# A change to a kernel

A Trainium2 kernel in Tile. Each change is traced through the code before it is run; then its result is given, and at the end why.

## The inputs

From the reference program:

~~~python
D_MODEL = 2048
BATCH = 1
SEQ = 256
DEPTH = 1
GRID_W = 64
CTX_LEN = 256
DA_HEADS = 8
DA_DH = 64
DA_DV = 2 * DA_DH
GLA_HEADS = 4
GLA_DK = 128
GLA_DV = 256
GLA_RANK = 16
GLA_TAU = 16.0
GLA_CHUNK = 64
PEER_HEADS = 8
PEER_NKEYS = 128
PEER_NEXP = PEER_NKEYS * PEER_NKEYS
PEER_DQ = 256
PEER_TOPK = 16
PEER_TOK_BLOCK = 128
Q_BLOCK = 128
ROPE_BASE = 10000.0
EPS = 1e-6
DA_QK_W = DA_HEADS * 2 * DA_DH
DA_V_W = DA_HEADS * DA_DV
GLA_QK_W = GLA_HEADS * GLA_DK
GLA_V_W = GLA_HEADS * GLA_DV
IN_WIDTHS = (DA_QK_W, DA_QK_W, DA_V_W, GLA_QK_W, GLA_QK_W, GLA_V_W, GLA_V_W, 2 * GLA_RANK, D_MODEL, D_MODEL)
IN_W = sum(IN_WIDTHS)
kernel_name = 'hybrid_diffattn_gla_peer_dit_block'
_drawn_inputs = setup_inputs
def setup_inputs(seed: int = 0) -> dict:
    key = jax.random.key(seed)
    ks = list(jax.random.split(key, 32))
    nrm = lambda shape, s: jax.random.normal(ks.pop(), shape, jnp.float32) * s
    D = D_MODEL
    return {
        'x': nrm((BATCH, SEQ, D), 1.0),
        'c': nrm((BATCH, D), 1.0),
        'ctx': nrm((BATCH, CTX_LEN, D), 1.0),
        'c_ctx': nrm((D,), 1.0),
        'ada_w': nrm((DEPTH, D, 6 * D), 0.5 * D ** -0.5),
        'ada_b': nrm((DEPTH, 6 * D), 0.01),
        'norm1_g': 1.0 + nrm((DEPTH, D), 0.02),
        'norm2_g': 1.0 + nrm((DEPTH, D), 0.02),
        'w_in': nrm((DEPTH, D, IN_W), D ** -0.5),
        'da_qn_g': 1.0 + nrm((DEPTH, DA_DH), 0.02),
        'da_kn_g': 1.0 + nrm((DEPTH, DA_DH), 0.02),
        'da_lam_q1': nrm((DEPTH, DA_DH), 0.1),
        'da_lam_k1': nrm((DEPTH, DA_DH), 0.1),
        'da_lam_q2': nrm((DEPTH, DA_DH), 0.1),
        'da_lam_k2': nrm((DEPTH, DA_DH), 0.1),
        'da_subln_g': 1.0 + nrm((DEPTH, DA_DV), 0.02),
        'gla_w2_f': nrm((DEPTH, GLA_RANK, GLA_QK_W), GLA_RANK ** -0.5),
        'gla_b_f': nrm((DEPTH, GLA_QK_W), 0.1),
        'gla_w2_b': nrm((DEPTH, GLA_RANK, GLA_QK_W), GLA_RANK ** -0.5),
        'gla_b_b': nrm((DEPTH, GLA_QK_W), 0.1),
        'gla_norm_g': 1.0 + nrm((DEPTH, GLA_DV), 0.02),
        'w_br_a': nrm((DEPTH, DA_V_W, D), DA_V_W ** -0.5),
        'w_br_b': nrm((DEPTH, GLA_V_W, D), GLA_V_W ** -0.5),
        'w_out': nrm((DEPTH, D, D), D ** -0.5),
        'peer_wq': nrm((DEPTH, D, PEER_HEADS * PEER_DQ), D ** -0.5),
        'peer_keys': nrm((DEPTH, PEER_HEADS, 2, PEER_NKEYS, PEER_DQ // 2), (PEER_DQ // 2) ** -0.5),
        'peer_u': nrm((DEPTH, PEER_NEXP, D), D ** -0.5),
        'peer_v': nrm((DEPTH, PEER_NEXP, D), 1.0),
    }
def setup_inputs(seed=0):
    import zlib
    import numpy as np
    out = dict(_drawn_inputs(seed))
    spreads = {}
    factors = {'norm1_g': 4.56,
     'da_qn_g': 8.0,
     'da_kn_g': 8.0,
     'da_lam_q1': 8.0,
     'da_lam_k1': 7.496,
     'da_lam_q2': 200.0,
     'da_lam_k2': 4.628,
     'da_subln_g': 180.339,
     'gla_b_f': 5.594,
     'gla_b_b': 5.371,
     'gla_norm_g': 18.993,
     'norm2_g': 21.846}
    for name, (base, spread) in spreads.items():
        noise = np.random.default_rng([zlib.crc32(name.encode()), seed]).standard_normal(out[name].shape)
        drawn = base * np.exp(spread * noise) if base else spread * noise
        out[name] = __import__('jax').numpy.asarray(drawn.astype(out[name].dtype))
    for name, factor in factors.items():
        out[name] = (out[name] * factor).astype(out[name].dtype)
    return out
~~~

## The kernel

This version passes the check below. Parts that the changes do not touch are left out, as marked.

~~~python
from contextlib import ExitStack
import concourse.bass as bass
import concourse.tile as tile
from concourse import mybir
from concourse._compat import with_exitstack
F32 = mybir.dt.float32
F32R = mybir.dt.float32r
U32 = mybir.dt.uint32
AF = mybir.ActivationFunctionType
OP = mybir.AluOpType
AX = mybir.AxisListType
PSUM = bass.MemoryType.PSUM
DRAM = bass.MemoryType.DRAM
D = 2048
T = 256
KT = 16
EPS = 1e-6
FMAX = 3.0e38
NGA = 8
NADA1, NADA2 = 28, 51
G0, G1 = 14, 46
C_ID, C_IOTA, C_SEL, C_END0 = 0, 128, 256, 258
# ... lines 23 to 26 left out
class Stream:
    def __init__(self, nc, pool, blocks, nraw, nsplit, look, on_pool=(), whole=()):
        self.nc, self.pool, self.blocks, self.on_pool, self.whole = nc, pool, blocks, on_pool, whole
        self.nraw, self.nsplit, self.look = nraw, nsplit, look
        self.raw, self.parts = {}, {}
        self.i = self.d = self.s = 0
        self.pend = []
    def later(self, f):
        self.pend.append(f)
    def flush(self):
        while self.pend:
            self.pend.pop(0)()
    def load_to(self, n):
        while self.d < min(n, len(self.blocks)):
            r = self.pool.tile([128, 1024], F32, name="wraw", bufs=self.nraw)
            self.nc.sync.dma_start(r, self.blocks[self.d])
            self.raw[self.d] = r
            self.d += 1
    def split_to(self, n):
        nc = self.nc
        while self.s < min(n, len(self.blocks)):
            self.load_to(self.s + self.nraw)
            r = self.raw.pop(self.s)
            if self.s in self.whole:
                self.parts[self.s] = (r, None)
                self.s += 1
                continue
            hi = self.pool.tile([128, 1024], F32R, name="whi", bufs=self.nsplit)
            lo = self.pool.tile([128, 1024], F32R, name="wlo", bufs=self.nsplit)
            nc.scalar.activation(hi, r, AF.Copy)
            e = nc.gpsimd if self.s in self.on_pool else nc.vector
            e.tensor_tensor(lo, r, hi.bitcast(F32), OP.subtract)
            self.parts[self.s] = (hi, lo)
            self.s += 1
        self.load_to(self.s + self.nraw)
    def next(self):
        self.split_to(self.i + self.look)
        p = self.parts.pop(self.i)
        self.i += 1
        self.flush()
        return p
class Jobs:
    def __init__(self):
        self.lanes = {}
    def add(self, lane, gen, wait=1):
        self.lanes.setdefault(lane, []).append([wait, gen])
    def tick(self, n=1):
        for lane in list(self.lanes.values()):
            if lane:
                j = lane[0]
                j[0] -= n
                if j[0] <= 0:
                    try:
                        j[0] = next(j[1]) or 1
                    except StopIteration:
                        lane.pop(0)
    def limit(self, lane, n):
        while len(self.lanes.get(lane, ())) > n:
            self.tick()
    def drain(self):
        while any(self.lanes.values()):
            self.tick()
@with_exitstack
def block_kernel(ctx, tc, a, out, dbg=None):
    nc = tc.nc
    ctx.enter_context(tc.manual_schedule())
    V, S, G, PE = nc.vector, nc.scalar, nc.gpsimd, nc.tensor
    cst = ctx.enter_context(tc.tile_pool(name="cst", bufs=1))
    wpool = ctx.enter_context(tc.tile_pool(name="wpool", bufs=1))
    dram = ctx.enter_context(tc.tile_pool(name="dram", bufs=1, space=DRAM))
    wa, br = (lambda i: [a["w_a"][2 * i], a["w_a"][2 * i + 1]]), (lambda i: [a["w_br"][i]])
    blocks, on_pool = [], set()
    for i in range(49 + NGA):
# ... lines 100 to 111 left out
    W = Stream(nc, wpool, blocks, 3, 3, 2, on_pool)
    jobs = Jobs()
    ccols = cst.tile([128, 2, KT], F32)
    nc.sync.dma_start(ccols, a["ccols"])
    K0 = cst.tile([128, C_END0], F32)
    ident = K0[:, C_ID:C_ID + 128]
    eps = cst.tile([128, 1], F32)
    V.memset(eps, EPS)
    one = cst.tile([128, 1], F32)
    V.memset(one, 1.0)
    def rsqrt(pool, v, shape, name, ytag=None, ttag=None):
        y = pool.tile(shape, F32, name=name + "y", tag=ytag or name + "y", bufs=1)
        t = pool.tile(shape, F32, name=name + "t", tag=ttag or name + "t", bufs=1)
        S.activation(t, v, AF.Ln, bias=eps[:, 0:1])
        S.activation(y, t, AF.Exp, scale=-0.5)
        V.scalar_tensor_tensor(t, v, EPS, y, op0=OP.add, op1=OP.mult)
        V.scalar_tensor_tensor(t, t, -0.5, y, op0=OP.mult, op1=OP.mult)
        V.scalar_tensor_tensor(y, t, 1.5, y, op0=OP.add, op1=OP.mult)
        return y
    def explog():
        S.preload_act_table_set("natural_log_exp_and_others")
    def split(hi, lo, x):
        S.activation(hi, x, AF.Copy)
        V.tensor_tensor(lo, x, hi.bitcast(F32), OP.subtract)
    nlam = cst.tile([128, 1], F32)
    mid = ExitStack()
    hpool = mid.enter_context(tc.tile_pool(name="hpool", bufs=1))
    H = hpool.tile([128, 2, KT, 512], F32R)
    scd = dram.tile([16, 128], F32)
    P = hpool.tile([128, P_END], F32)
    gcols = hpool.tile([128, 64], F32)
    gpart = hpool.tile([128, 64, 2], F32)
    pst = ExitStack()
    ps = pst.enter_context(tc.tile_pool(name="ps1", bufs=1, space=PSUM))
    def sp(name):
        return ps.tile([128, 512], F32, name="sp", bufs=5)
    with ExitStack() as st:
        p0 = st.enter_context(tc.tile_pool(name="p0", bufs=1))
        whole = {i for i in range(64) if i % 8 in (2, 5)}
        crow = p0.tile([16, 128], F32, name="crow", tag="sq", bufs=2)
        nc.scalar.dma_start(crow, a["c_row"])
        A = Stream(nc, p0, [a["ada1"][i] for i in range(64)], 5, 4, 3, (), whole)
# ... lines 154 to 156 left out
        gs1 = p0.tile([128, KT, 2], F32)
        ada1 = p0.tile([128, 32, 2], F32)
        o2048 = p0.tile([128, 128], F32)
        G.memset(o2048, 1.0 / 2048)
        xs = p0.tile([128, KT, 512], F32)
        sc = p0.tile([128, 2, KT], F32)
        cm = p0.tile([128, KT, 128], F32R)
        G.memset(cm.bitcast(F32), 0.0)
        cf = p0.tile([128, KT, 4], F32)
# ... lines 166 to 177 left out
        tot = p0.tile([128, 512], F32)
        def cols_job(g):
# ... lines 180 to 183 left out
            yield 1
            c = slice(4 * g, 4 * g + 4)
            V.tensor_tensor(ada1[:, c], acols[:, c],
                            P[:, P_ADAB:P_ADAB + 32][:, c, None].to_broadcast([128, 4, 2]), OP.add)
            if g >= 4:
                k0 = 4 * g - 16
                V.scalar_tensor_tensor(gs1[:, k0:k0 + 4], ada1[:, c], 1.0,
                                       P[:, P_N1 + k0:P_N1 + k0 + 4][:, :, None].to_broadcast([128, 4, 2]),
                                       op0=OP.add, op1=OP.mult)
                jobs.add("h", h_job(k0), 1)
        def h_job(k0):
            while normed[0] < k0 + 4:
                yield 1
            for n in range(6):
                if n < 4:
                    k = k0 + n
                    for s, c0 in ((1, 0), (0, 256)):
                        V.tensor_scalar(xs[:, k, c0:c0 + 256], xs[:, k, c0:c0 + 256], gs1[:, k, s:s + 1],
                                        ada1[:, k, s:s + 1], op0=OP.mult, op1=OP.add)
                if 1 <= n < 5:
                    S.activation(H[:, 0, k0 + n - 1], xs[:, k0 + n - 1], AF.Copy)
                if n >= 2:
                    k = k0 + n - 2
                    V.tensor_tensor(H[:, 1, k], xs[:, k], H[:, 0, k].bitcast(F32), OP.subtract)
                yield 1
        def norm_job():
            for k in range(0, KT, 4):
                nc.sync.dma_start(xs[:, k:k + 4, 0:256], a["ctx_t"][:, k:k + 4])
                nc.sync.dma_start(xs[:, k:k + 4, 256:512], a["x_t"][:, k:k + 4])
                yield 1
            yield 2
            for k in range(KT):
                if k == 0:
                    S.activation(tot, xs[:, 0], AF.Square)
                else:
                    sq = p0.tile([128, 512], F32, name="sq", bufs=2)
# ... lines 220 to 225 left out
            yield 2
            for k in range(0, KT, 2):
                G.tensor_tensor(xs[:, k:k + 2], xs[:, k:k + 2],
                                rstd[:, None, :].to_broadcast([128, 2, 512]), OP.mult)
                normed[0] = k + 2
                yield 1
        def lam_job():
            lamv = p0.tile([128, 4, 64], F32, name="lamv", tag="sq", bufs=2)
            nc.sync.dma_start(lamv, a["lam"][None].to_broadcast([128, 4, 64]))
            yield 4
            lsum = p0.tile([128, 2], F32)
            for i in range(2):
                V.scalar_tensor_tensor(lamv[:, 2 * i], lamv[:, 2 * i], 1.0, lamv[:, 2 * i + 1],
                                       op0=OP.mult, op1=OP.mult, accum_out=lsum[:, i:i + 1])
            S.activation(lsum, lsum, AF.Exp)
            V.tensor_tensor(nlam, lsum[:, 1:2], lsum[:, 0:1], OP.subtract)
            V.tensor_scalar(nlam, nlam, -0.2, None, op0=OP.add)
            yield
        jobs.add("norm", norm_job(), 1)
        jobs.add("norm", lam_job(), 1)
        for g in (0, 4, 1, 5, 2, 6, 3, 7):
            acc = ps.tile([128, 512], F32, name="acc", bufs=3)
            for q in range(8):
                hi, lo = A.next()
                for j in range(2):
                    k = q * 2 + j
                    c = slice(j * 512, (j + 1) * 512)
                    if lo is None:
                        PE.matmul(acc[0:4], cf[:, k], hi[:, c], start=False, stop=(k == KT - 1))
                    else:
                        PE.matmul(acc, cm[:, k], hi[:, c], start=(k == 0), stop=False)
                        PE.matmul(acc, cm[:, k], lo[:, c], start=False, stop=(k == KT - 1))
                jobs.tick()
            rows[g] = p0.tile([4, 512], F32, name="rows", bufs=1)
# ... lines 260 to 270 left out
    ypool = yst.enter_context(tc.tile_pool(name="ypool", bufs=1))
    o256 = ypool.tile([128, 128], F32)
    V.memset(o256, 1.0 / 256)
    YA = ypool.tile([128, 2, 8, 256], F32R)
    glr = ypool.tile([32, 512], F32)
    in2 = ExitStack()
    handoff = yst.enter_context(tc.tile_pool(name="handoff", bufs=1))
    ade = []
    def ada2_job(apool, i0, i1, wait):
        for q in range(2):
            cb = apool.tile([128, 1024], F32, name="cb")
            nc.sync.dma_start(cb, scd.rearrange("a b -> (a b)")[None, q * 1024:(q + 1) * 1024].to_broadcast([128, 1024]))
            for i in range(i0, i1):
                r = apool.tile([128, 1024], F32, name="a2", bufs=3)
# ... lines 285 to 289 left out
            while ade:
                ada2_sum(*ade.pop(0))
                yield 1
        c = slice(i0, i1)
        V.tensor_tensor(gcols[:, c], gpart[:, c, 0], gpart[:, c, 1], OP.add)
        V.tensor_tensor(gcols[:, c], gcols[:, c], P[:, P_ADAB + 32:P_ADAB + 96][:, c], OP.add)
    def ada2_sum(cb, i, q, r):
        V.scalar_tensor_tensor(r, r, 1.0, cb, op0=OP.mult, op1=OP.mult, accum_out=gpart[:, i, q:q + 1])
    def product(c0, n, out_, rhs=None, nk=KT):
        acc = ps.tile([128, 512], F32, name="acc", bufs=3)
        for k in range(nk):
            if k % 8 == 0:
                hi, lo = W.next()
            h = hi[:, (k % 8) * 128:(k % 8) * 128 + 128]
            l = lo[:, (k % 8) * 128:(k % 8) * 128 + 128]
            src = H if rhs is None else rhs
            mh, ml = src[:, 0, k, c0:c0 + n], src[:, 1, k, c0:c0 + n]
            PE.matmul(acc[:, :n], h, mh, start=(k == 0), stop=False)
            PE.matmul(acc[:, :n], h, ml, start=False, stop=False)
            PE.matmul(acc[:, :n], l, mh, start=False, stop=(k == nk - 1))
            if (k + 1) % (1024 // n) == 0:
                jobs.tick()
        W.later(lambda: out_(acc))
    def da_values(pool, vt, vh, vl):
        p = sp("vt")
        for b in range(4):
            PE.transpose(p[:, b * 128:(b + 1) * 128], vt[:, b * 128:(b + 1) * 128], ident)
        yield 1
        S.activation(vh, p, AF.Copy)
        yield 1
        V.tensor_tensor(vl, p, vh.bitcast(F32), OP.subtract)
        yield
    def newton(t, v, y):
        V.scalar_tensor_tensor(t, v, EPS, y, op0=OP.add, op1=OP.mult)
        V.scalar_tensor_tensor(t, t, -0.5, y, op0=OP.mult, op1=OP.mult)
        V.scalar_tensor_tensor(y, t, 1.5, y, op0=OP.add, op1=OP.mult)
    def da_head(pool, j, tq, sq, sk, vh, vl):
# ... lines 327 to 333 left out
        rk = pool.tile([128, 512], F32, name="rk", tag="sk", bufs=2)
        tk_ = pool.tile([128, 512], F32, name="rkt", tag="sw", bufs=1)
        rq = pool.tile([128, 4], F32, name="rq", bufs=2)
        tq_ = pool.tile([128, 4], F32, name="rqt", bufs=2)
# ... lines 338 to 346 left out
        sw = pool.tile([128, 2, 256], F32, name="sw", bufs=1)
# ... lines 348 to 354 left out
        mx = pool.tile([128, 4], F32, name="mx", bufs=2)
        z = pool.tile([128, 4], F32, name="z", bufs=2)
        r = pool.tile([128, 4], F32, name="r", bufs=2)
        ah = pool.tile([128, 4, 256], F32R, name="ah", bufs=1)
        al = pool.tile([128, 4, 256], F32R, name="al", bufs=1)
        sc, pt = {}, {}
        def scores(b):
            for m in range(2):
                s = sc[b, m] = sp("s")
                PE.matmul(s, tq[m * 64:m * 64 + 64, 512 + b * 128:640 + b * 128],
                          tq[m * 64:m * 64 + 64, 0:512], start=True, stop=True)
        def maxima(b):
            for m in range(2):
                V.reduce_max(mx[:, 2 * b + m:2 * b + m + 1], sc[b, m], axis=AX.X)
            c = slice(2 * b, 2 * b + 2)
            V.scalar_tensor_tensor(mx[:, c], mx[:, c], -1.0, rq[:, c], op0=OP.mult, op1=OP.mult)
        def exps(b):
            pt[b] = pool.tile([128, 2, 512], F32, name="pt", bufs=2)
            for m in range(2):
                i = 2 * b + m
                S.activation(pt[b][:, m], sc[b, m], AF.Exp, bias=mx[:, i:i + 1], scale=rq[:, i:i + 1],
                             accum_out=z[:, i:i + 1])
        def combine(b):
            c, p = 2 * b, pt[b]
            V.reciprocal(r[:, c:c + 2], z[:, c:c + 2])
            V.tensor_tensor(r[:, c + 1:c + 2], r[:, c + 1:c + 2], nlam, OP.mult)
            V.tensor_scalar(p[:, 0], p[:, 0], r[:, c:c + 1], None, op0=OP.mult)
            V.scalar_tensor_tensor(p[:, 0], p[:, 1], r[:, c + 1:c + 2], p[:, 0], op0=OP.mult, op1=OP.add)
        def turn(b):
            p = sp("at")
            for k in range(4):
                PE.transpose(p[:, k * 128:(k + 1) * 128], pt[b][:, 0, k * 128:(k + 1) * 128], ident)
            return p.rearrange("p (k q) -> p k q", k=4)
# ... lines 388 to 399 left out
        exps(1)
        c0, c1 = slice(0, 128), slice(128, 256)
        S.activation(ah[:, :, c0], p0, AF.Copy)
        yield 1
# ... lines 404 to 413 left out
    def da_out(pool, j, ah, al, vh, vl):
        o = sp("o")[:, 0:256]
        for k in range(4):
            c = slice(k * 128, (k + 1) * 128)
            PE.matmul(o, vh[:, c], ah[:, k], start=(k == 0), stop=False)
            PE.matmul(o, vh[:, c], al[:, k], start=False, stop=False)
            PE.matmul(o, vl[:, c], ah[:, k], start=False, stop=(k == 3))
        yield 1
        so = pool.tile([128, 256], F32, name="so", bufs=1)
        S.activation(so, o, AF.Square)
        og = pool.tile([128, 256], F32, name="og", bufs=1)
# ... lines 425 to 427 left out
        PE.matmul(pm, o128, so, start=True, stop=True)
        yield 1
        y = pool.tile([128, 256], F32, name="oy", bufs=1)
        t = pool.tile([128, 256], F32, name="ot", bufs=1)
        v = pool.tile([128, 256], F32, name="ov", tag="so", bufs=1)
# ... lines 433 to 446 left out
    def da_units(pool, j):
        t = {}
        def v_out(acc):
            vt = ev.tile([128, 512], F32, name="vt", bufs=2)
            S.activation(vt, acc, AF.Copy)
            jobs.limit("db", 0)
            t["vh"] = pool.tile([128, 512], F32R, name="vh", bufs=2)
            t["vl"] = pool.tile([128, 512], F32R, name="vl", bufs=2)
            jobs.add("dv", da_values(pool, vt, t["vh"], t["vl"]), 1)
        def k_out(acc):
            jobs.limit("da", 1)
            t["tq"] = pool.tile([128, 768], F32, name="tq", bufs=2)
            t["sk"] = pool.tile([128, 512], F32, name="sk", bufs=2)
            S.activation(t["sk"], acc, AF.Square)
            S.activation(t["tq"][:, 0:512], acc, AF.Copy, scale=P[:, P_KG:P_KG + 1])
        def q_out(acc):
            t["sq"] = pool.tile([128, 256], F32, name="sq", bufs=2)
            S.activation(t["sq"], acc[:, 0:256], AF.Square)
            S.activation(t["tq"][:, 512:768], acc[:, 0:256], AF.Copy, scale=P[:, P_QG:P_QG + 1])
            jobs.add("da", da_head(pool, j, t["tq"], t["sq"], t["sk"], t["vh"], t["vl"]), 1)
        product(0, 512, v_out)
        product(0, 512, k_out)
        product(256, 256, q_out)
    def gla_head(pool, h, kt, qt, vts, gr):
        def big(name, tag):
            return pool.tile([128, 512], F32, name=name, tag=tag, bufs=2)
        vn = pool.tile([128, 4, 256], F32, name="vn", bufs=1)
        bcol = [P[:, c + h:c + h + 1] for c in (P_BF, P_BB)]
        z, e, la, bt, pv = {}, {}, {}, {}, {}
        def values(u):
            pv[u] = sp("vn")
            for b in range(4):
                PE.transpose(pv[u][:, b * 128:(b + 1) * 128], vts[u][:, b * 128:(b + 1) * 128], ident)
        def values_copy(u):
            S.activation(vn[:, :, u * 128:(u + 1) * 128], pv[u].rearrange("p (b v) -> p b v", b=4), AF.Copy)
        def gate_in(d):
            z[d] = sp("z")
            PE.matmul(z[d], w2[:, d, h * 128:(h + 1) * 128], glr, start=True, stop=True)
        def gate_exp(d):
            e[d] = big("e", "X")
            S.activation(e[d], z[d], AF.Abs, bias=bcol[d])
            S.activation(e[d], e[d], AF.Exp, scale=-1.0)
        def gate_min(d):
            la[d] = big("la", "Y")
            V.tensor_scalar(la[d], z[d], bcol[d], 0.0, op0=OP.add, op1=OP.min)
        def gate_ln(d):
            S.activation(e[d], e[d], AF.Ln, bias=one[:, 0:1])
        def gate_sum(d):
            V.tensor_tensor(la[d], la[d], e[d], OP.subtract)
            bt[d] = pool.tile([128, 512], F32, name="bt", bufs=2)
            r = slice(None, None, 1 if d == 0 else -1)
            V.tensor_tensor_scan(bt[d][:, r], KG[:, C_SMF:C_SMF + 512], la[d][:, r], 0.0, op0=OP.mult, op1=OP.add)
        qi, ki, ks, dec = {}, {}, {}, {}
        def decays(d):
            b3 = bt[d].rearrange("p (c t) -> p c t", c=8)
            last = b3[:, :, 63:64] if d == 0 else b3[:, :, 0:1]
            qi[d] = pool.tile([128, 256], F32, name="q_in", bufs=2)
            ki[d] = pool.tile([128, 256], F32, name="k_in", bufs=2)
            dec[d] = pool.tile([128, 8], F32, name="de", bufs=2)
            ks[d] = big("k_st", "X")
            S.activation(qi[d], bt[d][:, 256:512], AF.Exp, scale=1.0 / 16)
            S.activation(ki[d], bt[d][:, 256:512], AF.Exp, scale=-1.0 / 16)
            S.activation(dec[d][:, :, None], last, AF.Exp, scale=1.0 / 16)
            V.tensor_tensor(ks[d].rearrange("p (c t) -> p c t", c=8), last.to_broadcast([128, 8, 64]), b3,
                            OP.subtract)
        def state_exp(d):
            S.activation(ks[d], ks[d], AF.Exp, scale=1.0 / 16)
            V.tensor_tensor(qi[d], qi[d], qt, OP.mult)
            V.tensor_tensor(ki[d], ki[d], kt[:, 256:512], OP.mult)
        def state_in(d):
            V.tensor_tensor(ks[d], ks[d], kt, OP.mult)
        am = pool.tile([128, 2, 2, 128], F32, name="am", bufs=1)
        att = {}
        def inner(d):
            if d == 0:
                att[0] = sp("att").rearrange("p (d b i) -> p d b i", d=2, b=2)
            for b in range(2):
                c = slice(b * 128, (b + 1) * 128)
                PE.matmul(att[0][:, d, b], ki[d][:, c], qi[d][:, c], start=True, stop=True)
        def inner_mask():
            for d in range(2):
                m = KG[:, (C_MF, C_MB)[d]:(C_MF, C_MB)[d] + 128].bitcast(U32)
                V.copy_predicated(am[:, d], m[:, None, :].to_broadcast([128, 2, 128]), att[0][:, d])
            V.tensor_tensor(am[:, 0], am[:, 0], am[:, 1], OP.add)
        kn, pk = {}, {}
        def turn(d):
            pk[d] = sp("kn")
            for b in range(4):
                c = slice(b * 128, (b + 1) * 128)
                PE.transpose(pk[d][:, c], ks[d][:, c], ident)
        def turn_copy(d):
            kn[d] = big("kn", "Y")
            S.activation(kn[d], pk[d], AF.Copy)
        order = {0: list(range(8)), 1: [3, 2, 1, 0, 7, 6, 5, 4]}
        states, cur, pst_ = {0: {}, 1: {}}, {}, {}
        def state_mm(d, i0):
            p = pst_[d, i0] = [sp("st") for _ in range(2)]
            for i in range(i0, min(i0 + 4, 7)):
                b, r = divmod(order[d][i], 2)
                PE.matmul(p[r][:, b % 2 * 256:b % 2 * 256 + 256], kn[d][r * 64:r * 64 + 64, b * 128:(b + 1) * 128],
                          vn[r * 64:r * 64 + 64, b], start=True, stop=True)
        def state_up(d, i0, n):
            for i in range(i0, i0 + n):
# ... lines 550 to 555 left out
                new = pool.tile([128, 256], F32, name="S", bufs=10)
# ... lines 557 to 622 left out
        for u in range(2):
            for b in range(2):
                PE.matmul(o[:, u * 256 + b * 128:u * 256 + b * 128 + 128], vn[:, 2 + b, u * 128:(u + 1) * 128],
                          am[:, 0, b], start=first, stop=False, skip_group_check=True)
                first = False
            for d in range(2):
                for c in range(4):
                    PE.matmul(o[:, u * 256 + c * 64:u * 256 + c * 64 + 64],
                              states[d][4 + c][:, u * 128:(u + 1) * 128], qi[d][:, c * 64:c * 64 + 64],
                              start=False, stop=(d == 1 and c == 3), skip_group_check=True)
        yield 1
        so = big("gso", "X")
# ... lines 635 to 644 left out
        y = pool.tile([128, 256], F32, name="gry", tag="k_in", bufs=2)
        t = pool.tile([128, 256], F32, name="grt", tag="k_in", bufs=2)
        S.activation(t, pm, AF.Ln, bias=eps[:, 0:1])
        S.activation(y, t, AF.Exp, scale=-0.5)
        yield 1
        newton(t, pm, y)
        V.tensor_tensor(og, og, y[:, None, :].to_broadcast([128, 2, 256]), OP.mult)
        yield 1
        yh, yl = (YB[:, i, 2 * h:2 * h + 2] for i in range(2))
        S.activation(yh, og, AF.Copy)
        yield 1
        V.tensor_tensor(yl, og, yh.bitcast(F32), OP.subtract)
        yield
    def gla_units(h, start):
        t = {"v": []}
        def k_out(acc):
            t["k"] = ev.tile([128, 512], F32, name="kt", bufs=2)
            S.activation(t["k"], acc, AF.Copy)
        def v_out(acc):
            vt = ev.tile([128, 512], F32, name="vt", bufs=2)
            S.activation(vt, acc, AF.Copy)
            t["v"].append(vt)
        def q_out(acc):
            t["q"] = ev.tile([128, 256], F32, name="qt", bufs=2)
            S.activation(t["q"], acc[:, 0:256], AF.Copy, scale=128.0 ** -0.5)
            t["r"] = ev.tile([128, 2, 256], F32, name="gr", bufs=2)
        def r_out(u, acc):
            S.activation(t["r"][:, u], acc[:, 0:256], AF.Copy)
            if u:
                S.activation(t["r"], t["r"], AF.Silu)
                explog()
                start(h, t["k"], t["q"], t["v"], t["r"])
        product(0, 512, k_out)
        product(0, 512, v_out)
        product(0, 512, v_out)
        product(256, 256, q_out)
        product(256, 256, lambda acc: r_out(0, acc))
        product(256, 256, lambda acc: r_out(1, acc))
    explog()
    with tc.tile_pool(name="dapool", bufs=1) as pool:
        K = pool.tile([128, C_END], F32)
        nc.sync.dma_start(K, a["consts"])
        o128 = pool.tile([128, 128], F32)
        V.memset(o128, 1.0 / 128)
        sub8 = pool.tile([128, 1], F32)
        V.tensor_scalar(sub8, P[:, P_SUB:P_SUB + 1], 0.8, None, op0=OP.mult)
        jobs.add("ada", ada2_job(pool, 0, NADA1, (3,)), 1)
        product(0, 512, lambda acc: S.activation(glr, acc[0:32], AF.Copy))
        for j in range(8):
            da_units(pool, j)
        held = []
        gla_units(0, lambda *t: held.append(t))
        W.flush()
        jobs.drain()
    ypool2 = yst.enter_context(tc.tile_pool(name="ypool2", bufs=1))
    YB = ypool2.tile([128, 2, 8, 256], F32R)
    gpool = in2.enter_context(tc.tile_pool(name="gpool", bufs=1))
    KG = gpool.tile([128, C_END2], F32)
    nc.sync.dma_start(KG, a["consts2"])
    w2 = gpool.tile([32, 2, 512], F32)
    V.memset(w2, 0.0)
    nc.sync.dma_start(w2[0:16, 0, :], a["w2f"])
    nc.sync.dma_start(w2[16:32, 1, :], a["w2b"])
    def gla_start(*t):
        jobs.limit("gla", 0)
        jobs.add("gla", gla_head(gpool, *t))
    ag = ExitStack()
    apool = ag.enter_context(tc.tile_pool(name="apool", bufs=1, side="right"))
    jobs.add("ada", ada2_job(apool, NADA1, NADA2, (2,)), 1)
    gla_start(*held[0])
    for h in range(1, 4):
        gla_units(h, gla_start)
    jobs.limit("ada", 0)
    ag.close()
    gapool = yst.enter_context(tc.tile_pool(name="gapool", bufs=1, side="right"))
    GA = {}
    def gate(m):
        def out_(acc):
            GA[m] = gapool.tile([128, 256], F32, name="ga", bufs=NGA + 2)
            S.activation(GA[m], acc[:, 0:256], AF.Copy)
        product(256, 256, out_)
    for m in range(NGA):
        gate(m)
    jobs.drain()
    if dbg:
        dbg("YA", YA.bitcast(F32).rearrange("p a k t -> p (a k t)"))
        dbg("YB", YB.bitcast(F32).rearrange("p a k t -> p (a k t)"))
        dbg("gcols", gcols[:, 0:NADA2])
        if dbg.upto == 1:
            in2.close()
            pst.close()
            yst.close()
            mid.close()
            return
    in2.close()
    ap2 = ExitStack()
    jobs.add("ada", ada2_job(ap2.enter_context(tc.tile_pool(name="apool2", bufs=1)), NADA2, 64, (5,)))
    with tc.tile_pool(name="mpool", bufs=1) as pool:
        for m in range(16):
            if m + NGA < 16:
                gate(m + NGA)
            t = {}
            def a_out(acc, m=m, t=t):
                ga = GA.pop(m)
                S.activation(ga, ga, AF.Sigmoid)
                t["z"] = pool.tile([128, 256], F32, name="zt", bufs=2)
                V.tensor_tensor(t["z"], acc[:, 0:256], ga, OP.mult)
            def g_out(acc, t=t):
                t["g"] = pool.tile([128, 256], F32, name="gb", bufs=2)
                S.activation(t["g"], acc[:, 0:256], AF.Sigmoid)
            def b_out(acc, m=m, t=t):
                V.tensor_tensor(t["g"], acc[:, 0:256], t["g"], OP.mult)
                V.tensor_tensor(t["z"], t["z"], t["g"], OP.add)
                split(H[:, 0, m, 0:256], H[:, 1, m, 0:256], t["z"])
            product(0, 256, a_out, YA, 8)
            product(256, 256, g_out)
            product(0, 256, b_out, YB, 8)
        W.flush()
        jobs.drain()
    ap2.close()
    yst.close()
    x2d = dram.tile([128, KT, T], F32)
    tab = ctx.enter_context(tc.tile_pool(name="tab", bufs=1, side="right"))
    h2st = ExitStack()
    hp2 = h2st.enter_context(tc.tile_pool(name="hp2", bufs=1, side="right"))
    I1T = tab.tile([128, T], F32)
    I2T = tab.tile([128, T], F32)
    GT = tab.tile([128, T], F32)
    g2 = tab.tile([128, KT], F32)
    H2 = hp2.tile([128, 2, KT, T], F32R)
    V.tensor_copy(g2, gcols[:, 48:64])
    with tc.tile_pool(name="xpool", bufs=1) as pool:
        x2 = pool.tile([128, KT, T], F32)
        nc.scalar.dma_start(x2, a["x_t"])
        gs2 = pool.tile([128, KT], F32)
        V.scalar_tensor_tensor(gs2, gcols[:, 32:48], 1.0, P[:, P_N2:P_N2 + 16], op0=OP.add, op1=OP.mult)
        o2048 = pool.tile([128, 128], F32)
        V.memset(o2048, 1.0 / 2048)
        tot = pool.tile([128, T], F32)
        sq = {}
        def x_out(m, acc):
            V.scalar_tensor_tensor(x2[:, m], acc[:, 0:256], gcols[:, m:m + 1], x2[:, m], op0=OP.mult, op1=OP.add)
            if m == 0:
                S.activation(tot, x2[:, m], AF.Square)
            else:
                sq[m] = pool.tile([128, T], F32, name="sq", bufs=2)
                S.activation(sq[m], x2[:, m], AF.Square)
                if m < KT - 1:
                    G.tensor_tensor(tot, tot, sq[m], OP.add)
        explog()
        for m in range(KT):
            product(0, 256, lambda acc, m=m: x_out(m, acc))
        W.flush()
        W.split_to(W.i + 3)
        nc.scalar.dma_start(x2d, x2)
        ss = sp("ss")[:, 0:256]
        PE.matmul(ss, o2048, tot, start=True, stop=False)
        PE.matmul(ss, o2048, sq[KT - 1], start=False, stop=True)
        rs = rsqrt(pool, ss, [128, T], "n2")
        hs = {}
        for k in range(KT + 1):
            if k < KT:
                h = pool.tile([128, T], F32, name="hs", bufs=4)
                sh = gcols[:, 16 + k:17 + k]
                V.scalar_tensor_tensor(h, x2[:, k], gs2[:, k:k + 1], rs, op0=OP.mult, op1=OP.mult)
                if k % 2:
                    S.activation(h, h, AF.Identity, bias=sh)
                    S.activation(H2[:, 0, k], h, AF.Copy)
                    G.tensor_tensor(H2[:, 1, k], h, H2[:, 0, k].bitcast(F32), OP.subtract)
                else:
                    S.activation(H2[:, 0, k], h, AF.Identity, bias=sh)
                    hs[k] = h, sh
            if k - 1 in hs:
                h, sh = hs.pop(k - 1)
                V.scalar_tensor_tensor(H2[:, 1, k - 1], h, sh, H2[:, 0, k - 1].bitcast(F32),
                                       op0=OP.add, op1=OP.subtract)
    mid.close()
    if dbg:
        dbg("h2", H2.bitcast(F32).rearrange("p a k t -> p (a k t)"))
    NB = 32
    act_a = ctx.enter_context(tc.tile_pool(name="act_a", bufs=1))
    A0 = act_a.tile([128, 128 - NB, T], F32)
    tst = ExitStack()
    tk = tst.enter_context(tc.tile_pool(name="tk", bufs=1))
    keys = tk.tile([128, 16, 128], F32)
    nc.scalar.dma_start(keys, a["keys_t"])
    top = tk.tile([128, 2, 128], F32)
    I1 = tk.tile([128, 2, 128], F32)
    I2 = tk.tile([128, 2, 128], F32)
    io16 = K0[:, C_IOTA:C_IOTA + 16]
    def best16(vals, idx, x):
        V.max(vals[:, 0:8], x)
        V.max_index(idx[:, 0:8], vals[:, 0:8], x)
        V.match_replace(out=x, in_to_replace=vals[:, 0:8], in_values=x, imm_value=-FMAX)
        V.max(vals[:, 8:16], x)
        V.max_index(idx[:, 8:16], vals[:, 8:16], x)
    def score(h, q):
        p = sp("sc")
        for i in range(2):
            for b in range(2):
                PE.matmul(p[:, (2 * b + i) * 128:(2 * b + i) * 128 + 128], q[i][:, b * 128:(b + 1) * 128],
                          keys[:, 2 * h + i], start=True, stop=True)
        yield 1
        s = tk.tile([128, 4, 128], F32, name="s", bufs=6)
        S.activation(s.rearrange("p a k -> p (a k)"), p, AF.Copy)
        jobs.add("route", route(h, s), 1)
        yield
    def route(h, s):
        for b in range(2):
            v = tk.tile([128, 2, 16], F32, name="v", bufs=2)
            iu = tk.tile([128, 2, 16], U32, name="iu", bufs=2)
            il = tk.tile([128, 2, 16], F32, name="il", bufs=2)
            for i in range(2):
                best16(v[:, i], iu[:, i], s[:, 2 * b + i])
                yield 1
            V.tensor_copy(il, iu)
            cand = tk.tile([128, 16, 16], F32, name="cand", bufs=2)
            V.tensor_tensor(cand, v[:, 0][:, :, None].to_broadcast([128, 16, 16]),
                            v[:, 1][:, None, :].to_broadcast([128, 16, 16]), OP.add)
            tv = top[:, b, 16 * h:16 * h + 16]
            pos = tk.tile([128, 16], U32, name="pos", bufs=2)
            best16(tv, pos, cand.rearrange("p a b -> p (a b)"))
            yield 2
            pu = tk.tile([128, 2, 16], U32, name="pu", bufs=2)
            pf = tk.tile([128, 2, 16], F32, name="pf", bufs=2)
            V.tensor_scalar(pu[:, 0], pos, 4, None, op0=OP.logical_shift_right)
            V.tensor_scalar(pu[:, 1], pos, 15, None, op0=OP.bitwise_and)
            V.tensor_copy(pf, pu)
            for i, dst in ((0, I1), (1, I2)):
                oh = tk.tile([128, 16, 16], F32, name="oh", bufs=2)
                V.tensor_tensor(oh, pf[:, i][:, :, None].to_broadcast([128, 16, 16]),
                                io16[:, None, :].to_broadcast([128, 16, 16]), OP.is_equal)
                V.tensor_tensor(oh, oh, il[:, i][:, None, :].to_broadcast([128, 16, 16]), OP.mult)
                V.reduce_sum(dst[:, b, 16 * h:16 * h + 16], oh, axis=AX.X)
                yield 1
    def weigh():
        yield 2
        t4 = top.rearrange("p b (h k) -> p b h k", h=8)
        m = tk.tile([128, 2, 8], F32, name="m")
        V.tensor_copy(m[:, :, :, None], t4[:, :, :, 0:1])
        V.tensor_tensor(t4, t4, m[:, :, :, None].to_broadcast([128, 2, 8, 16]), OP.subtract)
        yield 2
        S.activation(top, top, AF.Exp)
        yield 2
        z = tk.tile([128, 2, 8], F32, name="z")
        V.reduce_sum(z, t4, axis=AX.X)
        V.reciprocal(z, z)
        V.tensor_tensor(t4, t4, z[:, :, :, None].to_broadcast([128, 2, 8, 16]), OP.mult)
        yield 3
        p = sp("tt")
        p2 = sp("tt")
        for b in range(2):
            PE.transpose(p[:, b * 128:(b + 1) * 128], I1[:, b], ident)
            PE.transpose(p[:, 256 + b * 128:256 + (b + 1) * 128], I2[:, b], ident)
            PE.transpose(p2[:, b * 128:(b + 1) * 128], top[:, b], ident)
        S.activation(I1T, p[:, 0:256], AF.Copy)
        S.activation(I2T, p[:, 256:512], AF.Copy)
        S.activation(GT, p2[:, 0:256], AF.Copy)
        yield
    for h in range(8):
        qs = []
        def q_out(acc, h=h, qs=qs):
            q = tk.tile([128, 256], F32, name="q", bufs=4)
            S.activation(q, acc[:, 0:256], AF.Copy)
            qs.append(q)
            if len(qs) == 2:
                jobs.limit("route", 4)
                jobs.add("score", score(h, qs))
        if h == 0:
            acc = [ps.tile([128, 512], F32, name="acc", bufs=3)[:, 0:256] for i in range(2)]
            for k0, units in ((0, (0, 1)), (8, (0,)), (8, (1,))):
                w = [(i, W.next()) for i in units]
                for k in range(8):
                    c = slice(k * 128, (k + 1) * 128)
                    for i, (hi, lo) in w:
                        PE.matmul(acc[i], hi[:, c], H2[:, 0, k0 + k], start=(k0 + k == 0), stop=False)
                        PE.matmul(acc[i], lo[:, c], H2[:, 0, k0 + k], start=False, stop=False)
                        PE.matmul(acc[i], hi[:, c], H2[:, 1, k0 + k], start=False, stop=(k0 + k == KT - 1))
            W.later(lambda acc=acc, q_out=q_out: [q_out(o) for o in acc])
        else:
            for i in range(2):
                product(0, 256, q_out, H2)
    W.flush()
    jobs.limit("score", 0)
    jobs.add("route", weigh())
    A1 = None
    pool = None
    park = dram.tile([(G1 - G0) // 2, 128, 512], F32)
    def act(i, n=1):
        t, j = (A0, i) if i < 128 - NB else (A1, i - 128 + NB)
        return t[:, j:j + n].rearrange("p a t -> p (a t)")
    def experts_in(i0, out_):
        acc = ps.tile([128, 512], F32, name="acc", bufs=3)
        for i in range(2):
            o = acc[:, i * 256:(i + 1) * 256]
            for k in range(KT):
                if k % 8 == 0:
                    hi, lo = W.next()
                c = slice((k % 8) * 128, (k % 8) * 128 + 128)
                PE.matmul(o, hi[:, c], H2[:, 0, k], start=(k == 0), stop=False)
                PE.matmul(o, hi[:, c], H2[:, 1, k], start=False, stop=False)
                PE.matmul(o, lo[:, c], H2[:, 0, k], start=False, stop=(k == KT - 1))
                if k % 4 == 3:
                    jobs.tick()
        W.later(lambda: out_(i0, acc))
    def out_first(i, acc):
        S.activation(act(i, 2), acc, AF.Gelu)
    def out_park(i, acc):
        t = pool.tile([128, 512], F32, name="gelu")
        S.activation(t, acc, AF.Gelu)
        nc.scalar.dma_start(park[(i - G0) // 2], t)
    def out_last(i, acc):
        t = pool.tile([128, 512], F32, name="gelu")
        S.activation(t, acc, AF.Gelu)
        V.tensor_tensor(act(i, 2), act(i, 2), t, OP.mult)
    def fetch():
        for j in range((G1 - G0) // 2):
            t = pool.tile([128, 512], F32, name="back")
            nc.sync.dma_start(t, park[j])
            yield 4
            V.tensor_tensor(act(G0 + 2 * j, 2), act(G0 + 2 * j, 2), t, OP.mult)
            yield 4
    iota = K0[:, C_IOTA:C_IOTA + 128]
    def gains(pool, n):
        oh1, oh2, gp = {}, {}, {}
        def marks1(t0):
            oh1[t0] = pool.tile([128, n, 128], F32, name="oh1", bufs=3)
            V.tensor_tensor(oh1[t0], iota[:, None, :].to_broadcast([128, n, 128]),
                            I1T[:, t0:t0 + n][:, :, None].to_broadcast([128, n, 128]), OP.is_equal)
        def marks2(t0):
            oh2[t0] = pool.tile([128, n, 128], F32, name="oh2", bufs=2)
            for t in range(n):
                G.tensor_scalar(oh2[t0][:, t], iota, I2T[:, t0 + t:t0 + t + 1], None, op0=OP.is_equal)
                S.activation(oh1[t0][:, t], oh1[t0][:, t], AF.Copy, scale=GT[:, t0 + t:t0 + t + 1])
        def join(t0):
            o1, o2 = oh1.pop(t0), oh2.pop(t0)
            p = gp[t0] = sp("G")[:, 0:n * 128].rearrange("p (t i) -> p t i", t=n)
            for t in range(n):
                PE.matmul(p[:, t], o2[:, t], o1[:, t], start=True, stop=True)
        def apply(t0):
            p = gp.pop(t0)
            v = A0[:, 0:G0, t0:t0 + n].rearrange("p i t -> p t i")
            V.tensor_tensor(v, v, p[:, :, 0:G0], OP.mult)
            for t, n0, n1 in ((A0, G0, 128 - NB), (A1, 128 - NB, 128)):
                v = t[:, max(n0 - 128 + NB, 0) if t is A1 else n0:n1 if t is A0 else NB, t0:t0 + n]
                V.tensor_copy(v.rearrange("p i t -> p t i"), p[:, :, n0:n1])
        for m in range(T // n + 3):
            for f, lag in ((marks1, 0), (apply, 3), (join, 2), (marks2, 1)):
                if 0 <= m - lag < T // n:
                    f((m - lag) * n)
            yield 1
    for i in range(0, G0, 2):
        experts_in(i, out_first)
    W.flush()
    jobs.drain()
    tst.close()
    act_b = ctx.enter_context(tc.tile_pool(name="act_b", bufs=1))
    A1 = act_b.tile([128, NB, T], F32)
    with tc.tile_pool(name="gpool", bufs=1, side="right") as pool:
        jobs.add("gains", gains(pool, 2))
        for i in range(G0, G1, 2):
            experts_in(i, out_park)
        W.flush()
        jobs.drain()
    with tc.tile_pool(name="lpool", bufs=1, side="right") as pool:
        jobs.add("fetch", fetch())
        for i in range(G1, 128, 2):
            experts_in(i, out_last)
        W.flush()
    h2st.close()
    pst.close()
    ps = ctx.enter_context(tc.tile_pool(name="ps2", bufs=1, space=PSUM))
    pool = ctx.enter_context(tc.tile_pool(name="vpool", bufs=1, side="right"))
    banks = [ps.tile([128, 512], F32, name=f"y{n}") for n in range(8)]
    acc = [b[:, c:c + 256] for b in banks for c in (0, 256)]
    x2 = pool.tile([128, KT, T], F32)
    nc.scalar.dma_start(x2, x2d)
    parts = {}
    def part(i):
        hi = pool.tile([128, T], F32R, name="ahi", bufs=3)
        lo = pool.tile([128, T], F32R, name="alo", bufs=3)
        split(hi, lo, act(i))
        parts[i] = (hi, lo)
    part(0)
    for i in range(128):
        if i + 1 < 128:
            part(i + 1)
        ah, al = parts.pop(i)
        for q in range(2):
            hi, lo = W.next()
            for m in range(8 * q, 8 * q + 8):
                c = slice((m % 8) * 128, (m % 8) * 128 + 128)
                for n, (w, m_) in enumerate(((hi, ah), (hi, al), (lo, ah))):
                    PE.matmul(acc[m], w[:, c], m_, start=(i == 0 and n == 0 and m % 2 == 0),
                              stop=(i == 127 and n == 2), skip_group_check=True)
                if i == 127 and m % 2:
                    for o in (m - 1, m):
                        y = pool.tile([128, T], F32, name="y", bufs=4)
                        V.scalar_tensor_tensor(y, acc[o], g2[:, o:o + 1], x2[:, o], op0=OP.mult, op1=OP.add)
                        nc.sync.dma_start(out[o], y)
def layout(i):
    import numpy as np
    A = {k: np.asarray(v) for k, v in i.items()}
    c = np.ascontiguousarray
    def ktiles(w):
        n = w.shape[1] // 128
        return w.reshape(-1, 8, 128, n, 128).transpose(3, 0, 2, 1, 4).reshape(n, -1, 128, 1024)
    def cols(v):
        return v.reshape(-1, 128).T
    r = {}
    ada = A["ada_w"][0]
    r["ada1"] = c(ada[:, :4096].reshape(8, 2, 128, 2, 4, 512).transpose(4, 3, 0, 2, 1, 5).reshape(64, 128, 1024))
    r["ada2"] = c(ada[:, 4096:].T.reshape(64, 128, 2048))
    w = A["w_in"][0]
    at, offs = 0, {}
    for nme, n in (("dq", 1024), ("dk", 1024), ("dv", 1024), ("gq", 512), ("gk", 512), ("gv", 1024),
                   ("gr", 1024), ("glr", 32), ("ga", 2048), ("gb", 2048)):
        offs[nme] = at
        at += n
    starts = [offs["glr"]]
    for j in range(8):
        starts += [offs[n] + 128 * j for n in ("dv", "dk", "dq")]
    for h in range(4):
        starts += [offs["gk"] + 128 * h, offs["gv"] + 256 * h, offs["gv"] + 256 * h + 128,
                   offs["gq"] + 128 * h, offs["gr"] + 256 * h, offs["gr"] + 256 * h + 128]
    starts += [offs["ga"] + 128 * m for m in range(16)] + [offs["gb"] + 128 * m for m in range(16)]
    w = np.concatenate([w[:, s:s + 128] for s in starts], 1)
    r["w_a"] = c(ktiles(w).reshape(162, 128, 1024))
    r["w_br"] = c(np.stack([ktiles(A["w_br_a"][0])[:, 0], ktiles(A["w_br_b"][0])[:, 0]], 1).reshape(32, 128, 1024))
    r["w_o"] = c(ktiles(A["w_out"][0]).reshape(32, 128, 1024))
    r["w_q"] = c(ktiles(A["peer_wq"][0]).reshape(32, 128, 1024))
# ... lines 1076 to 1083 left out
    r["w2f"], r["w2b"] = c(A["gla_w2_f"][0]), c(A["gla_w2_b"][0])
    two = lambda v: np.concatenate([v, v])[:, None]
    r["params"] = c(np.concatenate([
        cols(A["norm1_g"][0]), cols(A["norm2_g"][0]), cols(A["ada_b"][0]), two(A["da_qn_g"][0]),
        two(A["da_kn_g"][0]), cols(A["da_subln_g"][0]), cols(A["gla_b_f"][0]), cols(A["gla_b_b"][0]),
        cols(A["gla_norm_g"][0])], 1))
    k0, k, kg = (np.zeros((128, n), np.float32) for n in (C_END0, C_END, C_END2))
    p = np.arange(128)
    k0[:, C_ID:C_ID + 128] = np.eye(128)
    k0[:, C_IOTA:C_IOTA + 128] = p[None]
    k0[:, C_SEL:C_SEL + 2] = p[:, None] % 2 == np.arange(2)[None]
    same = p[:, None] // 64 == p[None] // 64
    k[:, C_B64:C_B64 + 128] = same / 64
# ... lines 1097 to 1106 left out
    k[:, C_SIN:C_SIN + 256] = np.sin(ang) * np.where(p % 32 < 16, -1, 1)[:, None]
    r["consts0"], r["consts"], r["consts2"] = k0, k, kg
    return r
def kernel(**inputs):
# ... lines 1111 to 1113 left out
    arrays = layout(inputs)
    nc = bacc.Bacc("TRN2", target_bir_lowering=False, num_devices=1)
    a = {n: nc.dram_tensor(n, v.shape, mybir.dt.from_np(v.dtype), kind="ExternalInput").ap()
         for n, v in arrays.items()}
    out = nc.dram_tensor("out", (KT, 128, T), F32, kind="ExternalOutput").ap()
# ... lines 1119 to 1123 left out
~~~

## The check

Each version is built for the chip and then run in the instruction-level simulator with its race detector on. The run must end, and the outputs must be finite and agree with the reference within bounds. A version can fail by a data race, a semaphore race, a deadlock, NaN or inf, wrong values, a read of memory that it has not written, or a refusal by the build. The simulator fills memory that was never written with NaN and refuses most reads of bytes that still belong to an earlier tile. Tile gives a tile its slot at its first write; tiles of one tag take their slots in the order in which the code first writes them, while other ready work may be reordered; a deadlock over slots is found when the kernel is built. The race detector takes semaphore waits and drains, with what follows from them, as order. Queue order serves between TensorE's matmuls and transposes, except in the row-tile case below; on another engine it does not order a compute instruction's write after an earlier compute instruction's read, whatever the distance. It also counts as data races, when nothing orders them, two engines on one PSUM bank and 32-partition quadrant, reads included; two matmuls from different row tiles of one tiling mode into one bank and quadrant; and two Pool instructions in which different Q7 cores both read or both write the same 16 partitions, the cores being counted from each operand's start partition. A wait on an engine's compute instruction covers its earlier compute instructions. Most reads of SBUF or PSUM bytes last written under another tensor's name are refused, padding included.

## Change 1, to the kernel above

~~~diff
--- before.py
+++ after.py
@@ -795,14 +795,14 @@
         for m in range(KT):
             product(0, 256, lambda acc, m=m: x_out(m, acc))
         W.flush()
-        W.split_to(W.i + 3)
         nc.scalar.dma_start(x2d, x2)
         ss = sp("ss")[:, 0:256]
         PE.matmul(ss, o2048, tot, start=True, stop=False)
         PE.matmul(ss, o2048, sq[KT - 1], start=False, stop=True)
         rs = rsqrt(pool, ss, [128, T], "n2")
+        W.split_to(W.i + 3)
         hs = {}
-        for k in range(KT + 1):
+        def norm2(k):
             if k < KT:
                 h = pool.tile([128, T], F32, name="hs", bufs=4)
                 sh = gcols[:, 16 + k:17 + k]
@@ -818,6 +818,22 @@
                 h, sh = hs.pop(k - 1)
                 V.scalar_tensor_tensor(H2[:, 1, k - 1], h, sh, H2[:, 0, k - 1].bitcast(F32),
                                        op0=OP.add, op1=OP.subtract)
+        qacc = [ps.tile([128, 512], F32, name="acc", bufs=3)[:, 0:256] for i in range(2)]
+        def queries(k0, w):
+            for k in range(k0, k0 + 8):
+                c = slice((k - k0) * 128, (k - k0) * 128 + 128)
+                for i, (hi, lo) in w:
+                    PE.matmul(qacc[i], hi[:, c], H2[:, 0, k], start=(k == 0), stop=False)
+                    PE.matmul(qacc[i], lo[:, c], H2[:, 0, k], start=False, stop=False)
+                    PE.matmul(qacc[i], hi[:, c], H2[:, 1, k], start=False, stop=(k == KT - 1))
+        for k in range(11):
+            norm2(k)
+        queries(0, [(i, W.next()) for i in range(2)])
+        W.split_to(W.i + 2)
+        for k in range(11, KT + 1):
+            norm2(k)
+        for i in range(2):
+            queries(8, [(i, W.next())])
     mid.close()
     if dbg:
         dbg("h2", H2.bitcast(F32).rearrange("p a k t -> p (a k t)"))
@@ -911,16 +927,7 @@
                 jobs.limit("route", 4)
                 jobs.add("score", score(h, qs))
         if h == 0:
-            acc = [ps.tile([128, 512], F32, name="acc", bufs=3)[:, 0:256] for i in range(2)]
-            for k0, units in ((0, (0, 1)), (8, (0,)), (8, (1,))):
-                w = [(i, W.next()) for i in units]
-                for k in range(8):
-                    c = slice(k * 128, (k + 1) * 128)
-                    for i, (hi, lo) in w:
-                        PE.matmul(acc[i], hi[:, c], H2[:, 0, k0 + k], start=(k0 + k == 0), stop=False)
-                        PE.matmul(acc[i], lo[:, c], H2[:, 0, k0 + k], start=False, stop=False)
-                        PE.matmul(acc[i], hi[:, c], H2[:, 1, k0 + k], start=False, stop=(k0 + k == KT - 1))
-            W.later(lambda acc=acc, q_out=q_out: [q_out(o) for o in acc])
+            W.later(lambda: [q_out(o) for o in qacc])
         else:
             for i in range(2):
                 product(0, 256, q_out, H2)
~~~

### Trace

1. Hunks in order.
 - Hunk 1: `W.split_to(W.i + 3)` moves from before the x2d store to after `rsqrt`. It touches tags wraw, whi and wlo (three slots each). The k loop becomes `def norm2(k)`, touching tag hs (4 slots), H2, x2, gs2 and rs.
 - Hunk 2: adds `qacc` (two tiles of PSUM tag acc, 3 slots), `queries`, the calls norm2(0..10), a first query half, `W.split_to(W.i + 2)`, norm2(11..16), and two second halves.
 - Hunk 3: in `if h == 0` the local acc and its matmuls go. The deferred callback becomes `W.later(lambda: [q_out(o) for o in qacc])`, where it was `lambda acc=acc, q_out=q_out: ...`.

2. Weight stream. Let i0 be W.i after `W.flush()`. The last product's `next()` has left s at i0+1. The moved split raises s to i0+3, so blocks i0, i0+1 and i0+2 hold the three whi/wlo slots. The two `W.next()` calls in the first `queries` ask for i0+2 and i0+3, so they split nothing, and W.i becomes i0+2. `W.split_to(W.i + 2)` then splits block i0+3 into the slot of block i0. Do any reads of block i0 come later? `queries(0, ...)` was emitted before this split and holds all of them. The third `next()` asks for i0+4 and splits nothing. The fourth asks for i0+5 and splits i0+4 into the slot of i0+1, also last read in the first half. Unit order is 0, 1, 0, 1 with halves 0, 0, 8, 8, as in the removed `((0, (0, 1)), (8, (0,)), (8, (1,)))`. The stream closes.

3. Circular waits. The split of block i0+3 on ScalarE and VectorE (or Pool) waits for first-half matmuls, which read H2 rows 0 to 7. Row 7 is odd and is written wholly in norm2(7); row 6's low part is written in norm2(7) by the `k - 1 in hs` branch. All precede the split in code order, so nothing in the chain waits on norm2(11) or later. Row 10's low part is finished by norm2(11) from `hs[10]`, and at k=16 the test `15 in hs` is false because 15 is odd. Rows 8 to 15 are emitted before the second-half matmuls. At most one pending hs tile crosses an iteration, against four slots. No cycle is found.

4. Names in `norm2`. Its `h`, `sh` and `k` are local; `hs`, `pool`, `rs` and `x2` are block_kernel names, used while the xpool block is open. In `queries`, `(k - k0) * 128` spans 0 to 1023, within the [128, 1024] weight tile. F32R operands are the same pairs as before. Every call runs at once, so late binding changes nothing here.

5. PSUM. Tag acc has 3 banks and sp has 5, making 8. `qacc` takes two acc banks after `W.flush()` has emitted the last `x_out`, the reader of the last old acc. Each qacc tile is one [128, 512] fp32 tile, exactly one 2 KiB bank, so the two accumulation groups do not share a bank; the Trainium skill's PSUM page makes the first matmul's flag clear the bits of its own bank and quadrants only. `start=(k == 0)` occurs once per tile and `stop` on the last k=15 matmul. The h=1 product takes the third bank, and its first `next()` flushes the qacc readers. The matmuls close.

6. Deferred callback. When does the lambda run, and which `q_out` does it see? For h=0 the code defines `q_out(acc, h=0, qs=[])`, queues the lambda, and the loop body ends; nothing flushes there. For h=1, `qs = []` and `def q_out(acc, h=h, qs=qs)` rebind the name. Then `product(0, 256, q_out, H2)` reaches `W.next()` at k=0, whose `self.flush()` calls the lambda. The lambda's `q_out` is a free variable of block_kernel and is looked up at the call, so it is the h=1 function. The removed `q_out=q_out` default had fixed it to h=0.

7. First trips from there. The h=1 `q_out` is called with qacc[0] and qacc[1]: its qs reaches length 2 and `jobs.add("score", score(1, qs))` runs. Head 1's keys, `keys[:, 2 * h + i]`, are thus multiplied with head 0's queries. The two real head-1 products then call the same function through `product`'s bound `out_`, taking qs to lengths 3 and 4. The test `len(qs) == 2` is false both times, so those queries are written and never read. `score` uses q[0] and q[1] only. For h=2 a fresh qs is bound; its products bind `out_` as an argument, so heads 2 to 7 route normally. Score jobs are made for heads 1, 2, ..., 7 and never for 0.

8. Does a missing head stall anything? `jobs.limit("score", 0)` and `jobs.limit("route", 4)` count queued jobs only. `weigh()` is appended to lane route behind seven heads and runs without checking eight. The unread q tiles have writes but no later accessor, so they can release their slots. No deadlock comes of it.

9. Who writes head 0's columns? `top[:, b, 16 * h:16 * h + 16]` is written through `best16(tv, pos, ...)`, and `I1`/`I2` through `V.reduce_sum(dst[:, b, 16 * h:16 * h + 16], ...)`, only in `route(h, s)`. With h in 1..7 these cover columns 16 to 127. Columns 0 to 15 of all three tiles have no writer before `weigh`; there is no memset. In `weigh`, `V.tensor_copy(m[:, :, :, None], t4[:, :, :, 0:1])` reads column 0 of top for h=0, before any instruction writes it.

10. What those bytes hold. top lies in tk, on the left side above the new A0 (96 x 1 KiB = 96 KiB) and keys (8 KiB), if pools stack in opening order. The closed hpool had 64 KiB of H in that area, and p0, above it, had 20 KiB of wraw, 32 KiB of split tiles, 32 KiB of xs and more. The place about 104 KiB above wpool was therefore very probably owned by earlier tiles, and the read is refused. If untouched, it would be never-written memory. Both are the same kind of fault at that read; NaN in results could only come after it.

11. Ranking. The misplaced head 0 queries give head 1 wrong values, but these show only at the output comparison. The read of top column 0 in `weigh` is met earlier and on every schedule. The stream, PSUM and ordering places closed. The forecast is a failure by reading unwritten or stale bytes of `top`, caused by the lambda's late-bound `q_out`.

Verdict before the run: it reads memory that it has not written, or goes out of bounds (chance of passing: 2 in 100).

### Result

The version read memory that it had not written, or went out of bounds.

~~~text
RuntimeError: Attempt to read data for sbuf tensor top_10437 (id: 1490) accessed memory that's potentially conflicting with
  - YB_3957 (line 700, id: 656)
~~~

## Trying a fix

Steps 6 and 9 found this fault. The refused tensor `top_10437` is the `top` whose columns 0 to 15 no route job writes, and `YB_3957` is the earlier tile whose bytes lie there. The repair must hand qacc to the h=0 `q_out`, so the lambda has to bind it when it is made.

~~~diff
--- before.py
+++ after.py
@@ -928,5 +928,5 @@
                 jobs.add("score", score(h, qs))
         if h == 0:
-            W.later(lambda: [q_out(o) for o in qacc])
+            W.later(lambda q_out=q_out: [q_out(o) for o in qacc])
         else:
             for i in range(2):
~~~

The default argument fixes `q_out` to the h=0 function, with its own `qs` list. Score and route jobs then exist for heads 0 to 7, so all 128 columns of `top`, `I1` and `I2` are written before `weigh` reads them. No space or slot count changes. The remaining risk is a fault of the moved split or the interleaved queries that the refused read hid; the order of slots and of the accumulation groups recounts clean, so a pass is likely. Chance of passing: 88 in 100.

The patched version passed the check.

The run confirms that binding `q_out` when the lambda is made removes the refused read, and that the moved split and the interleaved queries pass with it; the patched version was not run on a chip. The patch cures the fault. It adds no wait and gives up no part of the change. No other printed callback needs the same mend: `qacc` is bound once, so it may stay free.

## Why change 1 failed

The deciding rule is Python's, visible in the code: a free name is looked up at the call, while a default argument is evaluated when the lambda is made. Before the change, the defaults `acc=acc, q_out=q_out` protected the callback across the loop's next pass. By the code, a chip would be harmed too (not run): head 0 would route on stale bytes and head 1 on head 0's queries.

The trace in hindsight. Steps 6, 7 and 9 decided it, and they hold. The recount agrees: with i0 for `W.i`, the blocks, slots and halves in step 2 hold, and so do the list lengths 2, 3 and 4. Step 10 rested on a guess about pool placement; the result settles that doubt, for the bytes belonged to `YB`, which the step did not name. Step 11 listed wrong values for head 1 beside the refused read; one binding causes both, and the patched version has neither.

To carry over. When an edit touches a callback deferred through `W.later`, list its free names and check which are rebound before the flush that runs it. Where the earlier value is meant, bind it when the callback is made, by a default or as an argument of the enclosing call, as `product` does with `out_`.
